# A change to a kernel

A Trainium2 kernel in Tile. Each change is traced through the code before it is run; then its result is given, and at the end why.

## The inputs

From the reference program:

~~~python
D_MODEL = 1024
BATCH = 1
SEQ = 1024
DEPTH = 1
MIX_WIDTH = D_MODEL
POOL_WIDTH = MIX_WIDTH // 2
POOL_WINDOWS = (2, 4, 8, 16)
N_POOL_GROUPS = len(POOL_WINDOWS)
POOL_GROUP_DIM = POOL_WIDTH // N_POOL_GROUPS
RET_WIDTH = MIX_WIDTH - POOL_WIDTH
RET_HEADS = 4
RET_HEAD_DIM = RET_WIDTH // RET_HEADS
RET_CHUNK = 128
ROPE_BASE = 10000.0
IN_WIDTH = POOL_WIDTH + 4 * RET_WIDTH
D_FF = 2816
EPS = 1e-6
kernel_name = "macaron_pool_retention_hybrid"
_drawn_inputs = setup_inputs
def setup_inputs(seed: int = 0) -> dict:
    key = jax.random.key(seed)
    ks = jax.random.split(key, 20)
    f32 = jnp.float32
    def nrm(k, shape, fan_in):
        return jax.random.normal(k, shape, f32) * (fan_in ** -0.5)
    def gain(k, shape):
        return 1.0 + 0.05 * jax.random.normal(k, shape, f32)
    L = DEPTH
    return {
        "x": jax.random.normal(ks[0], (BATCH, SEQ, D_MODEL), f32),
        "ffn1_norm": gain(ks[1], (L, D_MODEL)),
        "ffn1_w1": nrm(ks[2], (L, D_MODEL, D_FF), D_MODEL),
        "ffn1_w3": nrm(ks[3], (L, D_MODEL, D_FF), D_MODEL),
        "ffn1_w2": nrm(ks[4], (L, D_FF, D_MODEL), D_FF),
        "mix_norm": gain(ks[5], (L, D_MODEL)),
        "w_in": nrm(ks[6], (L, D_MODEL, IN_WIDTH), D_MODEL),
        "pool_w": nrm(ks[7], (L, N_POOL_GROUPS, POOL_GROUP_DIM, POOL_GROUP_DIM), POOL_GROUP_DIM),
        "pool_scale": gain(ks[8], (L, POOL_WIDTH)),
        "ret_norm": gain(ks[9], (L, RET_WIDTH)),
        "w_out": nrm(ks[10], (L, MIX_WIDTH, D_MODEL), MIX_WIDTH),
        "ffn2_norm": gain(ks[11], (L, D_MODEL)),
        "ffn2_w1": nrm(ks[12], (L, D_MODEL, D_FF), D_MODEL),
        "ffn2_w3": nrm(ks[13], (L, D_MODEL, D_FF), D_MODEL),
        "ffn2_w2": nrm(ks[14], (L, D_FF, D_MODEL), D_FF),
        "final_norm": gain(ks[15], (D_MODEL,)),
    }
def setup_inputs(seed=0):
    import zlib
    import numpy as np
    out = dict(_drawn_inputs(seed))
    spreads = {}
    factors = {'ret_norm': 3.411, 'ffn2_norm': 3.474}
    for name, (base, spread) in spreads.items():
        noise = np.random.default_rng([zlib.crc32(name.encode()), seed]).standard_normal(out[name].shape)
        drawn = base * np.exp(spread * noise) if base else spread * noise
        out[name] = __import__('jax').numpy.asarray(drawn.astype(out[name].dtype))
    for name, factor in factors.items():
        out[name] = (out[name] * factor).astype(out[name].dtype)
    return out
~~~

## The kernel

This version passes the check below.

~~~python
from contextlib import ExitStack
from itertools import chain
import concourse.bass as bass
import concourse.tile as tile
from concourse import mybir
from concourse._compat import with_exitstack
F32 = mybir.dt.float32
F32R = mybir.dt.float32r
AF = mybir.ActivationFunctionType
ALU = mybir.AluOpType
PSUM = bass.MemoryType.PSUM
DRAM = bass.MemoryType.DRAM
P = 128
T = 1024
D = 1024
FF = 2816
NK = D // P
NF = FF // P
HT = 512
EPS = 1e-6
HEADS = 4
WINDOWS = (2, 4, 8, 16)
CHUNKS = [list(range(a, b)) for a, b in ((0, 4), (4, 10), (10, 16), (16, 22))]
U = 512
PAD = 16
@with_exitstack
def block(ctx, tc, a):
    nc = tc.nc
    const = ctx.enter_context(tc.tile_pool(name="const", bufs=1))
    wp = ctx.enter_context(tc.tile_pool(name="wp", bufs=3))
    up = ctx.enter_context(tc.tile_pool(name="up", bufs=1))
    rp = ctx.enter_context(tc.tile_pool(name="rp", bufs=1))
    pp = ctx.enter_context(tc.tile_pool(name="pp", bufs=8, space=PSUM))
    dp = ctx.enter_context(tc.tile_pool(name="dp", bufs=1, space=DRAM))
    ones = const.tile([P, P], F32R, name="ones")
    nc.vector.memset(ones.bitcast(F32), 1.0)
    cols = const.tile([P, 40], F32, name="cols")
    g_ffn1, g_mix, g_ffn2, g_fin = (cols[:, 8 * i:8 * i + 8] for i in range(4))
    g_ret, s_pool = cols[:, 32:36], cols[:, 36:40]
    invc = const.tile([P, 16], F32, name="invc")
    def ps(n=HT):
        t = pp.tile([P, HT], F32, name="ps", tag="ps")
        return t[:, :n]
    def split(src, hi, lo, lo_eng=None):
        nc.scalar.copy(hi, src)
        (lo_eng or nc.vector).tensor_tensor(out=lo, in0=src, in1=hi.bitcast(F32), op=ALU.subtract)
    early = {}
    def fetch(*key, into=None):
        if key not in early:
            raw = wp.tile([P, U], F32, name="raw", tag="raw")
            nc.sync.dma_start(out=raw, in_=a[key[0]][key[1:]])
            early[key] = into or tuple(wp.tile([P, U], F32R, name="w" + p, tag="w" + p) for p in "hl")
            split(raw, *early[key])
    def unit(*key, then=None):
        fetch(*key)
        if then:
            fetch(*then)
        return early.pop(key)
    def mm3(out, l, r, start, stop):
        (lh, ll), (rh, rl) = l, r
        nc.tensor.matmul(out, lh, rh, start=start, stop=False)
        nc.tensor.matmul(out, ll, rh, start=False, stop=False)
        nc.tensor.matmul(out, lh, rl, start=False, stop=stop)
    def cut(pair, *idx):
        return tuple(x[idx] for x in pair)
    def halves(n=2):
        return [slice(i * T // n, (i + 1) * T // n) for i in range(n)]
    HV = halves()
    class Norm:
        def __init__(self, tmp):
            self.tmp = tmp
            self.r = rp.tile([P, T], F32, name="r", tag="r")
        def add(self, x, sl, first):
            if first:
                nc.scalar.activation(self.r[:, sl], x, AF.Square)
                return
            sq = self.tmp.tile([P, HT], F32, name="sq", tag="t0", bufs=2)[:, :sl.stop - sl.start]
            nc.scalar.activation(sq, x, AF.Square)
            nc.vector.tensor_tensor(out=self.r[:, sl], in0=self.r[:, sl], in1=sq, op=ALU.add)
        def finish(self, sl, tmp=None):
            r = self.r[:, sl]
            s = (tmp or self.tmp).tile([P, HT], F32, name="rs", tag="t1", bufs=2)[:, :sl.stop - sl.start]
            for _ in rstd(r, D, r, s):
                pass
    def rstd(sq, n, r, s, eng=nc.vector):
        w = r.shape[-1]
        def t(tag, dt=F32):
            return rp.tile([P, HT], dt, name=tag, tag=tag)[:, :w]
        hi, lo = t("n0", F32R), t("n1", F32R)
        split(sq, hi, lo)
        yield
        o = ps(w)
        nc.tensor.matmul(o, ones, hi, start=True, stop=False)
        nc.tensor.matmul(o, ones, lo, start=False, stop=True)
        v = t("n2")
        nc.vector.tensor_scalar(out=v, in0=o, scalar1=1.0 / n, scalar2=EPS, op0=ALU.mult, op1=ALU.add)
        nc.scalar.activation(r, v, AF.Abs_reciprocal_sqrt)
        eng.tensor_tensor(out=s, in0=r, in1=r, op=ALU.mult)
        eng.tensor_tensor(out=s, in0=s, in1=v, op=ALU.mult)
        eng.tensor_scalar(out=s, in0=s, scalar1=-0.5, scalar2=1.5, op0=ALU.mult, op1=ALU.add)
        eng.tensor_tensor(out=r, in0=r, in1=s, op=ALU.mult)
    def u_tile(k, pool=up):
        return tuple(pool.tile([P, T], F32R, name=f"u{p}{k}", tag=f"u{p}{k}") for p in "hl")
    def scale_split(x, gain, hi, lo):
        nc.scalar.activation(hi, x, AF.Copy, scale=gain)
        nc.vector.scalar_tensor_tensor(
            out=lo, in0=x, scalar=gain, in1=hi.bitcast(F32), op0=ALU.mult, op1=ALU.subtract
        )
    def ffn(pool, x, u, r, w13, w2, norm, done, feed=None, after=None, last=False):
        keys, at, per = [], 0, U // P
        for fbs in CHUNKS:
            keys += [(w13, fb, w, kk) for fb in fbs for kk in range(2) for w in range(2)]
            keys += [(w2, at + i) for i in range(NK * len(fbs) // per)]
            at += NK * len(fbs) // per
        follow = dict(zip(keys, keys[1:] + [after]))
        def weights(*key):
            return unit(*key, then=follow[key])
        at = 0
        for ci, fbs in enumerate(CHUNKS):
            final = last and ci == len(CHUNKS) - 1
            g = {}
            for i, fb in enumerate(fbs):
                if last and i < 4:
                    g[fb] = u_tile(i)
                else:
                    g[fb] = tuple(pool.tile([P, T], F32R, name=f"g{p}{i}", tag=f"g{p}{i}") for p in "hl")
                acc = [[ps() for _ in HV] for _ in range(2)]
                for kk in range(2):
                    for w in range(2):
                        wu = weights(w13, fb, w, kk)
                        for k in range(4):
                            kb = 4 * kk + k
                            if feed and ci == i == w == 0:
                                feed(kb)
                            st = cut(wu, slice(None), slice(k * P, k * P + P))
                            for h, sl in enumerate(HV):
                                mm3(acc[w][h], st, cut(u[kb], slice(None), sl), kb == 0, kb == NK - 1)
                    if norm:
                        norm.pop(0)()
                for h, sl in enumerate(HV):
                    s = pool.tile([P, HT], F32, name="s", tag="t0", bufs=2)
                    b = pool.tile([P, HT], F32, name="b", tag="t1", bufs=2)
                    nc.vector.tensor_tensor(out=s, in0=acc[0][h], in1=r[:, sl], op=ALU.mult)
                    nc.scalar.activation(s, s, AF.Silu)
                    nc.vector.tensor_tensor(out=b, in0=acc[1][h], in1=r[:, sl], op=ALU.mult)
                    nc.gpsimd.tensor_tensor(out=b, in0=s, in1=b, op=ALU.mult)
                    split(b, *cut(g[fb], slice(None), sl))
            tiles = [(d, fb) for d in range(NK) for fb in fbs]
            kept = {}
            def down(i):
                if i in kept:
                    return kept[i]
                if not final:
                    return weights(w2, at + i)
                if i < 3:
                    return unit(w2, at + i, then=(w2, at + i + 1) if i < 2 else None)
                if i % 2:
                    kept["u"] = u_tile(*[(4,), (5,), (6,), (7,), (0, ux)][(i - 3) // 2])
                fetch(w2, at + i, into=cut(kept["u"], slice(None), slice((i - 3) % 2 * U, (i - 3) % 2 * U + U)))
                kept[i] = unit(w2, at + i)
                return kept[i]
            runs = [[HV[0]], [slice(512, 768)], [slice(768, 1024)]] if final else [HV]
            for ri, sls in enumerate(runs):
                for i, (d, fb) in enumerate(tiles):
                    if i % per == 0:
                        wu = down(i // per)
                    if fb == fbs[0]:
                        acc = [ps(sl.stop - sl.start) for sl in sls]
                    st = cut(wu, slice(None), slice(i % per * P, i % per * P + P))
                    for o, sl in zip(acc, sls):
                        mm3(o, st, cut(g[fb], slice(None), sl), fb == fbs[0], fb == fbs[-1])
                    if fb != fbs[-1]:
                        continue
                    for o, sl in zip(acc, sls):
                        nc.vector.scalar_tensor_tensor(
                            out=x[d][:, sl], in0=o, scalar=0.5, in1=x[d][:, sl], op0=ALU.mult, op1=ALU.add
                        )
                        if ci == len(CHUNKS) - 1:
                            done(d, sl)
                    if final and (ri > 0 and d == 3 or d == NK - 1 and ri == len(runs) - 1):
                        done(None, runs[ri - 1 if d == 3 else ri][0])
            at += NK * len(fbs) // per
    h_dram = dp.tile([NK, P, T], F32, name="h_dram", tag="h_dram")
    f1 = tc.tile_pool(name="f1", bufs=1, reuse_waits="tile")
    pool = f1.__enter__()
    x = [pool.tile([P, T], F32, name=f"x{k}", tag=f"x{k}") for k in range(NK)]
    u = [u_tile(k) for k in range(NK)]
    n1 = Norm(pool)
    nc.scalar.dma_start(out=cols, in_=a["cols"])
    for sl in HV:
        nc.sync.dma_start(out=x[0][:, sl], in_=a["x"][0, :, sl])
    for k in range(1, NK):
        nc.scalar.dma_start(out=x[k], in_=a["x"][k])
    nc.scalar.dma_start(out=invc, in_=a["invc"])
    def feed1(k):
        for sl in HV:
            scale_split(x[k][:, sl], g_ffn1[:, k:k + 1], u[k][0][:, sl], u[k][1][:, sl])
    def norm1():
        for k in range(NK):
            for sl in HV:
                n1.add(x[k][:, sl], sl, k == 0)
        n1.finish(HV[0])
    um = []
    nm = [None]
    def done1(d, sl):
        if not um:
            um.extend(u_tile(k) for k in range(NK))
            nm[0] = Norm(pool)
        nc.gpsimd.dma_start(out=h_dram[d, :, sl], in_=x[d][:, sl])
        scale_split(x[d][:, sl], g_mix[:, d:d + 1], um[d][0][:, sl], um[d][1][:, sl])
        nm[0].add(x[d][:, sl], sl, d == 0)
    ffn(pool, x, u, n1.r, "f1_w13", "f1_w2", [norm1, lambda: n1.finish(HV[1])], done1, feed1, ("w_t", 3, 0))
    f1.__exit__(None, None, None)
    u, r = um, nm[0].r
    cr = tc.tile_pool(name="cr", bufs=1, reuse_waits="tile", side="right")
    cpool = cr.__enter__()
    ma = tc.tile_pool(name="ma", bufs=1, reuse_waits="tile")
    pool = ma.__enter__()
    cat = [None] * 8
    cosr = pool.tile([P, T], F32, name="cosr")
    sinr = pool.tile([P, T], F32, name="sinr")
    rcol = const.tile([P, NK], F32, name="rcol")
    r_dram = dp.tile([1, T], F32, name="r_dram", tag="r_dram")
    blks = [("w_t", b, kk) for b in (3, 2, 1, 0, 4, 8, 12, 5, 9, 13, 6, 10, 14, 7, 11, 15) for kk in range(2)]
    follow = dict(zip(blks, blks[1:] + [("w_o", 0, 1)]))
    follow["w_t", 12, 1] = ("w_v", 0, 0)
    follow["w_t", 14, 1] = ("w_v", 1, 0)
    def proj(blk, evac):
        acc = [ps() for _ in HV]
        for kk in range(2):
            wu = unit("w_t", blk, kk, then=follow["w_t", blk, kk])
            for k in range(4):
                kb = 4 * kk + k
                st = cut(wu, slice(None), slice(k * P, k * P + P))
                for h, sl in enumerate(HV):
                    mm3(acc[h], st, cut(u[kb], slice(None), sl), kb == 0, kb == NK - 1)
                if kb < NK - 1:
                    yield
        for h, sl in enumerate(HV):
            evac(sl, acc[h])
        yield
    def run(gen, n=None):
        while n is None or n > 0:
            if next(gen, run) is run:
                return
            n = None if n is None else n - 1
    def proj_v(pair):
        vh = pool.tile([P, NK, 256], F32R, name="vh", tag="vh")
        vl = pool.tile([P, NK, 256], F32R, name="vl", tag="vl")
        for t0 in (0, 4):
            acc = [ps(256) for _ in range(4)]
            for q in range(4):
                last = ("w_t", 5 + 2 * pair, 0) if t0 else ("w_v", pair, 0)
                wu = unit("w_v", pair, q, then=("w_v", pair, q + 1) if q < 3 else last)
                for kb in (2 * q, 2 * q + 1):
                    rhs = cut(wu, slice(None), slice(kb % 2 * 256, kb % 2 * 256 + 256))
                    for i, o in enumerate(acc):
                        tb = t0 + i
                        mm3(o, cut(u[kb], slice(None), slice(tb * P, tb * P + P)), rhs, kb == 0, kb == NK - 1)
            for i, o in enumerate(acc):
                tb = t0 + i
                scale_split(o, rcol[:, tb:tb + 1], vh[:, tb], vl[:, tb])
        return vh, vl
    def rope(name):
        n = 2 if name == "q" else 1
        w, bufs = (HT, 3) if name == "q" else (T, 2)
        out = [
            tuple(pool.tile([P, w], F32R, name=name + p, tag=name + p, bufs=bufs) for p in "hl") for _ in range(n)
        ]
        def evac(sl, o):
            e = pool.tile([P, HT], F32, name="e", tag="t0", bufs=2)
            f = pool.tile([P, HT], F32, name="f", tag="t1", bufs=2)
            nc.vector.tensor_tensor(out=e, in0=o, in1=cosr[:, sl], op=ALU.mult)
            nc.scalar.copy(f[0:64], o[64:128])
            nc.scalar.copy(f[64:128], o[0:64])
            nc.gpsimd.tensor_tensor(out=f, in0=f, in1=sinr[:, sl], op=ALU.mult)
            nc.gpsimd.tensor_tensor(out=e, in0=e, in1=f, op=ALU.add)
            hi, lo = cut(out[0], slice(None), sl) if n == 1 else out[sl.start // HT]
            split(e, hi, lo)
        return out, evac
    def gate():
        sg = pool.tile([P, T], F32, name="sg", tag="sg", bufs=2)
        def evac(sl, o):
            nc.vector.tensor_tensor(out=sg[:, sl], in0=o, in1=r[:, sl], op=ALU.mult)
            nc.scalar.activation(sg[:, sl], sg[:, sl], AF.Silu)
        return sg, evac
    acc, parts, decs = {}, {}, {}
    def scores(hd, h, j):
        if hd not in decs:
            decs[hd] = pool.tile([P, T], F32, name="dec", tag="dec", bufs=1)
            nc.sync.dma_start(out=decs[hd], in_=a["decay"][hd])
        q, k = qs[hd][h], ks[hd][0]
        at = max(0, j * P - h * HT)
        n, off = HT - at, h * HT + at - j * P
        s = ps(n)
        mm3(s, cut(k, slice(None), slice(j * P, j * P + P)), cut(q, slice(None), slice(at, HT)), True, True)
        e = pool.tile([P, HT], F32, name="p", tag="t0", bufs=2)[:, :n]
        ph = pool.tile([P, HT], F32R, name="ph", tag="ph", bufs=2)[:, :n]
        pl = pool.tile([P, HT], F32R, name="pl", tag="pl", bufs=2)[:, :n]
        nc.vector.tensor_tensor(out=e, in0=s, in1=decs[hd][:, off:off + n], op=ALU.mult)
        split(e, ph, pl)
        parts[hd, h, j] = (ph, pl), at
    def values(hd, h, j):
        if j == 0:
            acc[hd, h] = ps()
        p, at = parts.pop((hd, h, j))
        vs = slice(hd % 2 * P, hd % 2 * P + P)
        mm3(acc[hd, h][:, at:], cut(vs_of[hd // 2], slice(None), j, vs), p, j == 0, j == 4 * h + 3)
    def close(hd, h):
        if h == 0:
            cat[4 + hd] = tuple(cpool.tile([P, T], F32R, name=f"c{p}{hd}") for p in "hl")
        sl, o = HV[h], acc.pop((hd, h))
        sq = pool.tile([P, HT], F32, name="osq", tag="t1", bufs=2)
        ro = pool.tile([P, HT], F32, name="ro", tag="ro", bufs=1)
        nc.scalar.activation(sq, o, AF.Square)
        yield from rstd(sq, P, ro, sq, nc.vector if hd == HEADS - 1 and h else nc.gpsimd)
        nc.vector.tensor_tensor(out=ro, in0=o, in1=ro, op=ALU.mult)
        nc.vector.scalar_tensor_tensor(
            out=ro, in0=ro, scalar=g_ret[:, hd:hd + 1], in1=sgs[hd][:, sl], op0=ALU.mult, op1=ALU.mult
        )
        split(ro, *cut(cat[4 + hd], slice(None), sl))
    pool_dram = dp.tile([4, P, T], F32, name="pool_dram", tag="pool_dram")
    wpu = unit("pool_w")
    def pool_in(gi):
        w = WINDOWS[gi]
        t = pool.tile([P, PAD + T], F32, name="pu", tag="vh")
        nc.vector.memset(t[:, 0:PAD], 0.0)
        out = []
        def evac(sl, o):
            nc.vector.tensor_tensor(out=t[:, PAD + sl.start:PAD + sl.stop], in0=o, in1=r[:, sl], op=ALU.mult)
            if sl is not HV[-1]:
                return
            cur, step = t, 1
            for lv in range(gi + 1):
                nxt = pool.tile([P, PAD + T], F32, name="pw", tag=("vl", "dec")[lv % 2])
                lo = 2 << lv
                nc.vector.tensor_tensor(
                    out=nxt[:, lo:], in0=cur[:, lo:], in1=cur[:, lo - step:PAD + T - step], op=ALU.add
                )
                cur, step = nxt, step * 2
            x, s = t[:, PAD:], cur[:, PAD:]
            nc.vector.tensor_tensor(out=s[:, :w], in0=s[:, :w], in1=invc[:, :w], op=ALU.mult)
            nc.vector.tensor_tensor(out=x[:, :w], in0=s[:, :w], in1=x[:, :w], op=ALU.subtract)
            nc.vector.scalar_tensor_tensor(
                out=x[:, w:], in0=s[:, w:], scalar=1.0 / w, in1=x[:, w:], op0=ALU.mult, op1=ALU.subtract
            )
            hi, lo = tuple(pool.tile([P, T], F32R, name="e" + p, tag="k" + p, bufs=2) for p in "hl")
            split(x, hi, lo)
            out.extend((hi, lo))
        return out, evac
    def pool_out(gi, e):
        for h, sl in enumerate(HV):
            o = ps()
            mm3(o, cut(wpu, slice(None), slice(gi * P, gi * P + P)), cut(e, slice(None), sl), True, True)
            s = pool.tile([P, HT], F32, name="po", tag="t0", bufs=2)
            nc.scalar.activation(s, o, AF.Copy, scale=s_pool[:, gi:gi + 1])
            nc.gpsimd.dma_start(out=pool_dram[gi, :, sl], in_=s)
    es = {}
    begun = []
    for n, gi in enumerate((3, 2, 1, 0)):
        es[gi], ev = pool_in(gi)
        begun.append(proj(gi, ev))
        run(begun[-1], NK - 1)
        if n < 2:
            nm[0].finish(HV[n], pool)
        if n > 0:
            run(chain(*begun))
            begun = []
        if n == 1:
            nc.sync.dma_start(out=cosr, in_=a["cos"])
            nc.sync.dma_start(out=sinr, in_=a["sin"])
            nc.gpsimd.tensor_tensor(out=cosr, in0=cosr, in1=r, op=ALU.mult)
            nc.gpsimd.tensor_tensor(out=sinr, in0=sinr, in1=r, op=ALU.mult)
            nc.sync.dma_start(out=r_dram, in_=r[0:1, :])
            nc.sync.dma_start(out=rcol, in_=r_dram.rearrange("o (c p) -> p (o c)", p=P))
    qs, ks, sgs, vs_of = {}, {}, {}, {}
    def heads_proj(hd):
        qs[hd], eq = rope("q")
        yield from proj(4 + hd, eq)
        ks[hd], ek = rope("k")
        yield from proj(8 + hd, ek)
        sgs[hd], eg = gate()
        yield from proj(12 + hd, eg)
    first = heads_proj(0)
    pool_out(3, es[3])
    run(first, NK)
    pool_out(2, es[2])
    run(first, NK)
    pool_out(1, es[1])
    run(first)
    vs_of[0] = proj_v(0)
    pool_out(0, es[0])
    wo = {}
    def w_out(d, kbs, then=None):
        if d not in wo:
            wo[d] = [ps() for _ in HV], {}
        acc, wus = wo[d]
        for kb in kbs:
            if kb // 4 != wus.get("at"):
                wus["at"], wus["w"] = kb // 4, unit("w_o", d, kb // 4, then=then if kb == kbs[-1] else None)
            st = cut(wus["w"], slice(None), slice(kb % 4 * P, kb % 4 * P + P))
            first = not wus.get("begun")
            wus["begun"] = True
            for h, sl in enumerate(HV):
                mm3(acc[h], st, cut(cat[kb], slice(None), sl), first, kb == kbs[-1] and kb == order[-1])
            yield
        wus.pop("at")
    order = (4, 5, 6, 0, 1, 2, 3, 7)
    def pool_back():
        for gi in range(4):
            cat[gi] = u_tile(gi)
            for sl in HV:
                raw = wp.tile([P, U], F32, name="raw", tag="raw")
                nc.sync.dma_start(out=raw, in_=pool_dram[gi, :, sl])
                split(raw, cat[gi][0][:, sl], cat[gi][1][:, sl])
                yield
    steps = [(hd, h, j) for hd in range(HEADS) for h in range(2) for j in range(4 * (h + 1))]
    closing = []
    scores(*steps[0])
    for i, (hd, h, j) in enumerate(steps):
        if h == j == 0:
            if hd < 3:
                fill = heads_proj(hd + 1)
            else:
                back = pool_back()
                fill = chain(w_out(0, order[:3]), w_out(1, order[:3]), w_out(0, order[3:7]), w_out(1, order[3:7]))
        if i + 1 < len(steps):
            scores(*steps[i + 1])
        run(fill, 2 if hd < 3 else 1)
        if hd == 3:
            run(back, 1)
        values(hd, h, j)
        for c in closing:
            run(c)
        closing = []
        if j == 4 * h + 3:
            closing.append(close(hd, h))
            run(closing[0], 1)
            if h:
                run(fill)
                if hd == 1:
                    vs_of[1] = proj_v(1)
    fill = w_out(2, order[:7])
    run(fill, 3)
    run(closing[0])
    run(fill)
    ma.__exit__(None, None, None)
    ux = ctx.enter_context(tc.tile_pool(name="ux", bufs=1, reuse_waits="tile"))
    f2 = ctx.enter_context(tc.tile_pool(name="f2", bufs=1, reuse_waits="tile"))
    y = [f2.tile([P, 2, T], F32, name=f"y{k}", tag=f"y{k}") for k in range(NK // 2)]
    x = [y[k // 2][:, k % 2] for k in range(NK)]
    for k in range(NK):
        nc.gpsimd.dma_start(out=x[k], in_=h_dram[k])
    u = [u_tile(k, ux if k < 4 else up) for k in range(NK)]
    n2 = Norm(f2)
    for d in range(NK):
        run(w_out(d, order[7:] if d < 3 else order, ("f2_w13", 0, 0, 0) if d == NK - 1 else None))
        for h, sl in enumerate(HV):
            nc.vector.tensor_tensor(out=x[d][:, sl], in0=wo[d][0][h], in1=x[d][:, sl], op=ALU.add)
            scale_split(x[d][:, sl], g_ffn2[:, d:d + 1], u[d][0][:, sl], u[d][1][:, sl])
            n2.add(x[d][:, sl], sl, d == 0)
    cr.__exit__(None, None, None)
    pool = ctx.enter_context(tc.tile_pool(name="f3", bufs=1, reuse_waits="tile", side="right"))
    nf = [None]
    def done2(d, sl):
        if nf[0] is None:
            nf[0] = Norm(pool)
        if d is not None:
            nf[0].add(x[d][:, sl], sl, d == 0)
            return
        nf[0].finish(sl)
        for k in range(NK):
            nc.vector.scalar_tensor_tensor(
                out=x[k][:, sl], in0=x[k][:, sl], scalar=g_fin[:, k:k + 1], in1=nf[0].r[:, sl],
                op0=ALU.mult, op1=ALU.mult,
            )
            if k % 2:
                nc.sync.dma_start(out=a["out"][k - 1:k + 1, :, sl].rearrange("k p t -> p k t"), in_=y[k // 2][:, :, sl])
    ffn(pool, x, u, n2.r, "f2_w13", "f2_w2", [lambda sl=sl: n2.finish(sl) for sl in HV], done2, last=True)
def _tables(np):
    f = np.float32
    half = 64
    inv = f(1.0) / (f(10000.0) ** (np.arange(0, P, 2, dtype=f) / f(P)))
    ang = np.arange(T, dtype=f)[:, None] * inv[None, :]
    cos, sin = np.cos(ang).astype(f).T, np.sin(ang).astype(f).T
    cos2 = np.concatenate([cos, cos], 0)
    sin2 = np.concatenate([-sin, sin], 0)
    lg = np.log1p(-np.exp2(f(-5.0) - np.arange(HEADS, dtype=f))).astype(f).astype(np.float64)
    rel = np.arange(T)[None, :] - np.arange(P)[:, None]
    dec = np.exp(lg[:, None, None] * np.maximum(rel, 0)[None]) * (rel >= 0)[None] * float(P) ** -0.5
    invc = np.tile((1.0 / np.arange(1, 17)).astype(f)[None], (P, 1))
    return cos2, sin2, dec.astype(f), invc
def _arrange(np, i):
    c = np.ascontiguousarray
    def lhs(w):
        k, n = w.shape
        return c(w.reshape(2, 4, P, n // P, P).transpose(3, 0, 2, 1, 4).reshape(n // P, 2, P, U))
    def w13(w1, w3):
        return c(np.stack([lhs(w1), lhs(w3)], 1))
    def w2(w):
        b = w.reshape(NF, P, NK, P)
        out = []
        for fbs in CHUNKS:
            t = b[fbs].transpose(2, 0, 1, 3).reshape(-1, P, P)
            out.append(t.reshape(-1, 4, P, P).transpose(0, 2, 1, 3).reshape(-1, P, U))
        return c(np.concatenate(out, 0))
    w_in = i["w_in"][0]
    pool, q, k, v, g = (w_in[:, 512 * j:512 * j + 512] for j in range(5))
    wt = np.concatenate([lhs(pool), lhs(q), lhs(k), lhs(g)], 0)
    wv = v.reshape(4, 2, P, 2, 256).transpose(3, 0, 2, 1, 4).reshape(2, 4, P, U)
    colv = lambda z: z.reshape(-1, P).T
    cols = np.concatenate(
        [colv(i[n]) for n in ("ffn1_norm", "mix_norm", "ffn2_norm", "final_norm", "ret_norm", "pool_scale")], 1
    )
    cos2, sin2, dec, invc = _tables(np)
    return {
        "x": c(i["x"][0].T.reshape(NK, P, T)),
        "cols": c(cols),
        "f1_w13": w13(i["ffn1_w1"][0], i["ffn1_w3"][0]),
        "f1_w2": w2(i["ffn1_w2"][0]),
        "w_t": c(wt),
        "w_v": c(wv),
        "pool_w": c(i["pool_w"][0].transpose(1, 0, 2).reshape(P, 512)),
        "w_o": lhs(i["w_out"][0]),
        "f2_w13": w13(i["ffn2_w1"][0], i["ffn2_w3"][0]),
        "f2_w2": w2(i["ffn2_w2"][0]),
        "cos": c(cos2),
        "sin": c(sin2),
        "decay": c(dec),
        "invc": c(invc),
    }
def kernel(**inputs):
    import numpy as np
    import concourse.bacc as bacc
    from concourse.bass_utils import run_bass_kernel_spmd
    arrays = _arrange(np, {n: np.asarray(v) for n, v in inputs.items()})
    nc = bacc.Bacc("TRN2", target_bir_lowering=False, num_devices=1)
    args = {
        n: nc.dram_tensor(f"in_{n}", v.shape, mybir.dt.from_np(v.dtype), kind="ExternalInput").ap()
        for n, v in arrays.items()
    }
    args["out"] = nc.dram_tensor("out_y", (NK, P, T), F32, kind="ExternalOutput").ap()
    with tile.TileContext(nc) as tc:
        block(tc, args)
    r = run_bass_kernel_spmd(nc, [{f"in_{n}": v for n, v in arrays.items()}], core_ids=[0])
    y = r.results[0]["out_y"]
    return np.ascontiguousarray(y.reshape(D, T).T).reshape(1, T, D)
~~~

## The check

Each version is built for the chip and then run in the instruction-level simulator with its race detector on. The run must end, and the outputs must be finite and agree with the reference within bounds. A version can fail by a data race, a semaphore race, a deadlock, NaN or inf, wrong values, a read of memory that it has not written, or a refusal by the build. The simulator fills memory that was never written with NaN and refuses most reads of bytes that still belong to an earlier tile. Tile gives a tile its slot at its first write; tiles of one tag take their slots in the order in which the code first writes them, while other ready work may be reordered; a deadlock over slots is found when the kernel is built. The race detector takes semaphore waits and drains, with what follows from them, as order. Queue order serves between TensorE's matmuls and transposes, except in the row-tile case below; on another engine it does not order a compute instruction's write after an earlier compute instruction's read, whatever the distance. It also counts as data races, when nothing orders them, two engines on one PSUM bank and 32-partition quadrant, reads included; two matmuls from different row tiles of one tiling mode into one bank and quadrant; and two Pool instructions in which different Q7 cores both read or both write the same 16 partitions, the cores being counted from each operand's start partition. A wait on an engine's compute instruction covers its earlier compute instructions. Most reads of SBUF or PSUM bytes last written under another tensor's name are refused, padding included.

## Change 1, to the kernel above

~~~diff
--- before.py
+++ after.py
@@ -33,7 +33,9 @@
     pp = ctx.enter_context(tc.tile_pool(name="pp", bufs=8, space=PSUM))
     dp = ctx.enter_context(tc.tile_pool(name="dp", bufs=1, space=DRAM))
     ones = const.tile([P, P], F32R, name="ones")
-    nc.vector.memset(ones.bitcast(F32), 1.0)
+    raw = wp.tile([P, U], F32, name="raw", tag="raw")
+    nc.vector.memset(raw[:, :P], 1.0)
+    nc.scalar.copy(ones, raw[:, :P])
     cols = const.tile([P, 40], F32, name="cols")
     g_ffn1, g_mix, g_ffn2, g_fin = (cols[:, 8 * i:8 * i + 8] for i in range(4))
     g_ret, s_pool = cols[:, 32:36], cols[:, 36:40]
@@ -115,6 +117,10 @@
         follow = dict(zip(keys, keys[1:] + [after]))
         def weights(*key):
             return unit(*key, then=follow[key])
+        if feed:
+            fetch(*keys[0])
+            feed(0)
+            follow[keys[0]] = None
         at = 0
         for ci, fbs in enumerate(CHUNKS):
             final = last and ci == len(CHUNKS) - 1
@@ -130,8 +136,8 @@
                         wu = weights(w13, fb, w, kk)
                         for k in range(4):
                             kb = 4 * kk + k
-                            if feed and ci == i == w == 0:
-                                feed(kb)
+                            if feed and ci == i == w == 0 and kb < NK - 1:
+                                feed(kb + 1)
                             st = cut(wu, slice(None), slice(k * P, k * P + P))
                             for h, sl in enumerate(HV):
                                 mm3(acc[w][h], st, cut(u[kb], slice(None), sl), kb == 0, kb == NK - 1)
@@ -187,12 +193,14 @@
     u = [u_tile(k) for k in range(NK)]
     n1 = Norm(pool)
     nc.scalar.dma_start(out=cols, in_=a["cols"])
-    for sl in HV:
-        nc.sync.dma_start(out=x[0][:, sl], in_=a["x"][0, :, sl])
-    for k in range(1, NK):
-        nc.scalar.dma_start(out=x[k], in_=a["x"][k])
     nc.scalar.dma_start(out=invc, in_=a["invc"])
+    nc.sync.dma_start(out=x[0][:, HV[0]], in_=a["x"][0, :, HV[0]])
     def feed1(k):
+        if k == 0:
+            nc.sync.dma_start(out=x[0][:, HV[1]], in_=a["x"][0, :, HV[1]])
+        for n in range(1, 3) if k == 0 else (2 * k + 1, 2 * k + 2):
+            if n < NK:
+                nc.sync.dma_start(out=x[n], in_=a["x"][n])
         for sl in HV:
             scale_split(x[k][:, sl], g_ffn1[:, k:k + 1], u[k][0][:, sl], u[k][1][:, sl])
     def norm1():
@@ -225,7 +233,7 @@
     follow = dict(zip(blks, blks[1:] + [("w_o", 0, 1)]))
     follow["w_t", 12, 1] = ("w_v", 0, 0)
     follow["w_t", 14, 1] = ("w_v", 1, 0)
-    def proj(blk, evac):
+    def proj(blk, evac, late=None):
         acc = [ps() for _ in HV]
         for kk in range(2):
             wu = unit("w_t", blk, kk, then=follow["w_t", blk, kk])
@@ -234,6 +242,8 @@
                 st = cut(wu, slice(None), slice(k * P, k * P + P))
                 for h, sl in enumerate(HV):
                     mm3(acc[h], st, cut(u[kb], slice(None), sl), kb == 0, kb == NK - 1)
+                if kb == 3 and late:
+                    late()
                 if kb < NK - 1:
                     yield
         for h, sl in enumerate(HV):
@@ -267,17 +277,20 @@
         out = [
             tuple(pool.tile([P, w], F32R, name=name + p, tag=name + p, bufs=bufs) for p in "hl") for _ in range(n)
         ]
+        todo = []
         def evac(sl, o):
-            e = pool.tile([P, HT], F32, name="e", tag="t0", bufs=2)
+            e = pool.tile([P, HT], F32, name="e", tag="e", bufs=2)
             f = pool.tile([P, HT], F32, name="f", tag="t1", bufs=2)
             nc.vector.tensor_tensor(out=e, in0=o, in1=cosr[:, sl], op=ALU.mult)
             nc.scalar.copy(f[0:64], o[64:128])
             nc.scalar.copy(f[64:128], o[0:64])
             nc.gpsimd.tensor_tensor(out=f, in0=f, in1=sinr[:, sl], op=ALU.mult)
             nc.gpsimd.tensor_tensor(out=e, in0=e, in1=f, op=ALU.add)
-            hi, lo = cut(out[0], slice(None), sl) if n == 1 else out[sl.start // HT]
-            split(e, hi, lo)
-        return out, evac
+            todo.append((e, cut(out[0], slice(None), sl) if n == 1 else out[sl.start // HT]))
+        def late():
+            for e, pair in todo:
+                split(e, *pair)
+        return out, evac, late
     def gate():
         sg = pool.tile([P, T], F32, name="sg", tag="sg", bufs=2)
         def evac(sl, o):
@@ -308,17 +321,21 @@
         mm3(acc[hd, h][:, at:], cut(vs_of[hd // 2], slice(None), j, vs), p, j == 0, j == 4 * h + 3)
     def close(hd, h):
         if h == 0:
-            cat[4 + hd] = tuple(cpool.tile([P, T], F32R, name=f"c{p}{hd}") for p in "hl")
+            if hd == HEADS - 1:
+                cat[4 + hd] = u_tile(7)
+            else:
+                cat[4 + hd] = tuple(cpool.tile([P, T], F32R, name=f"c{p}{hd}") for p in "hl")
         sl, o = HV[h], acc.pop((hd, h))
-        sq = pool.tile([P, HT], F32, name="osq", tag="t1", bufs=2)
-        ro = pool.tile([P, HT], F32, name="ro", tag="ro", bufs=1)
+        eng = nc.vector if hd == HEADS - 1 and h else nc.gpsimd
+        sq, y, ro = (pool.tile([P, HT], F32, name=n, tag=n, bufs=1) for n in ("sq", "y", "ro"))
         nc.scalar.activation(sq, o, AF.Square)
-        yield from rstd(sq, P, ro, sq, nc.vector if hd == HEADS - 1 and h else nc.gpsimd)
-        nc.vector.tensor_tensor(out=ro, in0=o, in1=ro, op=ALU.mult)
         nc.vector.scalar_tensor_tensor(
-            out=ro, in0=ro, scalar=g_ret[:, hd:hd + 1], in1=sgs[hd][:, sl], op0=ALU.mult, op1=ALU.mult
+            out=y, in0=o, scalar=g_ret[:, hd:hd + 1], in1=sgs[hd][:, sl], op0=ALU.mult, op1=ALU.mult
         )
-        split(ro, *cut(cat[4 + hd], slice(None), sl))
+        yield from rstd(sq, P, ro, sq, eng)
+        eng.tensor_tensor(out=y, in0=y, in1=ro, op=ALU.mult)
+        yield
+        split(y, *cut(cat[4 + hd], slice(None), sl))
     pool_dram = dp.tile([4, P, T], F32, name="pool_dram", tag="pool_dram")
     wpu = unit("pool_w")
     def pool_in(gi):
@@ -375,12 +392,12 @@
             nc.sync.dma_start(out=rcol, in_=r_dram.rearrange("o (c p) -> p (o c)", p=P))
     qs, ks, sgs, vs_of = {}, {}, {}, {}
     def heads_proj(hd):
-        qs[hd], eq = rope("q")
+        qs[hd], eq, late = rope("q")
         yield from proj(4 + hd, eq)
-        ks[hd], ek = rope("k")
-        yield from proj(8 + hd, ek)
+        ks[hd], ek, late_k = rope("k")
+        yield from proj(8 + hd, ek, late)
         sgs[hd], eg = gate()
-        yield from proj(12 + hd, eg)
+        yield from proj(12 + hd, eg, late_k)
     first = heads_proj(0)
     pool_out(3, es[3])
     run(first, NK)
@@ -430,19 +447,18 @@
         if hd == 3:
             run(back, 1)
         values(hd, h, j)
-        for c in closing:
-            run(c)
-        closing = []
+        closing = [(due + 2, c) if due == i and not run(c, 1) else (due, c) for due, c in closing]
         if j == 4 * h + 3:
-            closing.append(close(hd, h))
-            run(closing[0], 1)
+            closing = [(i + 2, close(hd, h))] + [c for c in closing if c[0] > i]
+            run(closing[0][1], 1)
             if h:
                 run(fill)
                 if hd == 1:
                     vs_of[1] = proj_v(1)
     fill = w_out(2, order[:7])
-    run(fill, 3)
-    run(closing[0])
+    for _, c in reversed(closing):
+        run(fill, 3)
+        run(c)
     run(fill)
     ma.__exit__(None, None, None)
     ux = ctx.enter_context(tc.tile_pool(name="ux", bufs=1, reuse_waits="tile"))
@@ -451,7 +467,7 @@
     x = [y[k // 2][:, k % 2] for k in range(NK)]
     for k in range(NK):
         nc.gpsimd.dma_start(out=x[k], in_=h_dram[k])
-    u = [u_tile(k, ux if k < 4 else up) for k in range(NK)]
+    u = [u_tile(k, up if 4 <= k < 7 else ux) for k in range(NK)]
     n2 = Norm(f2)
     for d in range(NK):
         run(w_out(d, order[7:] if d < 3 else order, ("f2_w13", 0, 0, 0) if d == NK - 1 else None))
~~~

### Trace

1. The diff in order.
- `ones` is filled through a `wp` tile of tag `raw`: memset, then a ScalarE copy.
- `ffn` fetches `keys[0]` and calls `feed(0)` early; later feeds run one block ahead.
- The x loads move into `feed1`, on the sync queue.
- `proj` gains a `late` callback at `kb == 3`. `rope` holds its `e` tiles (new tag `e`, 2 buffers) and splits them in `late`.
- `close` takes `cat[7]` from `u_tile(7)`, uses tags `sq`, `y`, `ro` (1 buffer each), multiplies gain and gate in first, and gains a second `yield`.
- `heads_proj` passes the callbacks on.
- The step loop gives each closing a due index. The tail drains `reversed(closing)`.
- FFN2 takes `u[7]` from `ux`.

2. `ones`: is anything read that was not written? `nc.vector.memset(raw[:, :P], 1.0)` writes columns 0..127 and the copy reads just those. Both operands are SBUF and legal for ScalarE. Closed.

3. Feeds: is x[k] loaded, in code order, before `feed1(k)` reads it? `feed1(0)` issues x[0]'s second half, x[1] and x[2]; `feed1(1)` issues 3 and 4; `feed1(2)` issues 5 and 6; `feed1(3)` issues 7, as 8 fails `n < NK`. Each k lies behind its load. `norm1` runs at the end of kk = 0, when feeds 0..4 are done, so all eight loads stand before it. At block kb the loop calls `feed(kb + 1)`, and `u[kb]` was fed one trip earlier (`u[0]` by `feed(0)`). With `follow[keys[0]] = None`, `unit` fetches `keys[1]` when it is used. Closed.

4. Late splits: is k or q read before its split? A projection has 8 yields, so a head has 24. In the first trip of a head, step 0 takes yields 1 and 2. The q split comes at `kb == 3` of the k projection, yield 12, local step 5. The k split comes at yield 20, local step 9. The lookahead `scores(*steps[i + 1])` for the next head runs at local step 11, before that step's fill, when 22 yields are done. Both splits precede it. For head 0, `run(first)` exhausts all of it first.
The two `e` buffers hold the q halves until yield 12; the k halves come at yield 16, and are freed at yield 20. No cycle over tag `e`.

5. Tags of `close`: could a new closing need `y`, `sq`, `ro`, `n0` or `n1` while the old one still reads them? Closings start at steps 3, 11, 15, 23, 27, 35, 39, 47. With `due + 2` each but the last, which the tail finishes, gets its second part 2 steps later and its last part 4 steps later. The one from 11 ends at 15, and the list comprehension runs before the new `close` is begun. Since `run` always returns None, `not run(c, 1)` is true and spent generators stay in the list; running a spent one returns at once. The single buffers are passed on in code order.

6. PSUM: the accumulator `o` is now read only in the first part, by `AF.Square` and by the VectorE multiply, which has one PSUM input. In head 3 the two w_out pairs take 4 tiles, with one accumulator, up to two score tiles and the rstd output: 8 at most. Two readers on one bank are serialised by Tile. Closed.

7. Space in the mixer: the new tags add 2 × 2048 (`e`) + 2048 (`sq`) + 2048 (`y`) = 8192 bytes, and the pair leaving `cr` gives back 2 × 4096 = 8192. The total there is unchanged. FFN2's `ux` grows by 8 KiB in a phase whose pools come to about 197 KiB, under the roughly 208 KiB that the Trainium skill's SBUF page gives.

8. `cat[7]` in `up` slot 7: `um[7]` is last read in head 3's projections, which finish during head 2, and the first write of `cat[7]` is at step 43. FFN2's `u[7]` stands in `ux`, so it does not displace `cat[7]` while w_out still reads it. Closed.

9. Is each `cat[4 + hd]` complete before w_out reads it? Now `close` writes `cat` in its third part: `split(y, *cut(cat[4 + hd], slice(None), sl))`, after the new `yield`. For hd = 2, h = 1, the closing starts at i = 35 (head 2 covers steps 24..35) with due 37.
- i = 37: the second part runs: the rest of `rstd` and the multiply into `y`, then the yield. Due becomes 39.
- i = 39: the split writes `cat[6][:, 512:1024]`, hi and lo.

Head 3 starts at i = 36 with `fill = chain(w_out(0, order[:3]), ...)`, and `order[:3]` is (4, 5, 6). `run(fill, 1)` takes one kb per step: kb 4 at i = 36, kb 5 at i = 37, kb 6 at i = 38. At i = 38 the line `mm3(acc[h], st, cut(cat[kb], slice(None), sl), ...)` reads `cat[6]` over both HV halves.

So the second half of `cat[6]` is read at step 38 and first written at step 39. In the version before, `for c in closing: run(c)` finished the closing at i = 36, two trips ahead of the read.

10. Could Tile's ordering rescue it? Dependencies are taken in trace order, so the matmul read gets no edge to a write traced later; instead the later write waits for the read. The first half of `cat[6]` was split at step 31 (closing begun at 27), so the tile has its slot and the matmul can go ahead. Columns 512..1023 hold nothing written under this name on any schedule: either never-written NaN or an earlier pool's bytes.

11. The tail: spent closings at the back of `reversed(closing)` let `w_out(2, order[:7])` run out before the last closing; it reads cats 4, 5, 6, 0..3 and not 7, so no further fault. `cat[7]` is complete before `order[7:]` reads it.

12. Ranking: the space, slot and PSUM suspicions close. The read of `cat[6]`'s second half one step before its split is certain on every schedule and is met as the matmul reads its moving operand, before any output exists. The expected failure is a refused read of memory not written under that tensor, rather than a NaN carried to the output.

Verdict before the run: it reads memory that it has not written, or goes out of bounds (chance of passing: 4 in 100).

### Result

The version read memory that it had not written, or went out of bounds.

~~~text
RuntimeError: Attempt to read data for sbuf tensor ch2_7121 (id: 970) accessed memory that's uninitialized
~~~

## Trying a fix

Step 9 found this fault: `ch2` is the hi tile of `cat[6]`, allocated in `close(2, 0)`; columns 512..1023 are split at step 39 but read at 38. Either the split or the read must move. Delaying `cat[6]` in head 3's `w_out` pieces keeps the `due + 2` spacing.

~~~diff
--- before.py
+++ after.py
@@ -441,5 +441,5 @@
             else:
                 back = pool_back()
-                fill = chain(w_out(0, order[:3]), w_out(1, order[:3]), w_out(0, order[3:7]), w_out(1, order[3:7]))
+                fill = chain(w_out(0, order[:2]), w_out(1, order[:2]), w_out(0, order[2:7]), w_out(1, order[2:7]))
         if i + 1 < len(steps):
             scores(*steps[i + 1])
~~~

Steps 36 to 39 read only `cat[4]` and `cat[5]`; `cat[6]` is first read at step 40, after its split at 39. `cat[0]` to `cat[3]` follow at 41 to 44, complete at 37, 39, 41 and 43. The second accumulator pair opens one step earlier, still at most 8 PSUM tiles. Two more weight units pass through `wp`. What remains is a later fault in the tail or FFN2 that the refused read hid. Chance of passing: 88 in 100.

The patched version passed the check.

The pass confirms that the reordered read meets written columns in the simulator; the patched version was not run on a chip. The patch cures the fault: kb 6 comes one step after its split. The late splits and `due + 2` spacing stay. It gives up one fetch of `("w_o", d, 1)` serving kbs 4, 5 and 6 for d = 0 and 1. Closing one step apart would also mend it, with the split at 37.

## Why change 1 failed

The check's text fails a version that reads memory it has not written. Tile takes dependencies in code order, so it gives a read no edge to a write traced after it. Before the change, `for c in closing: run(c)` finished each closing but the last one step after it began; the last was finished in the tail.

A chip would be harmed (not run): by the code, the product for d = 0 takes stale bytes, and the later split never reaches it.

The trace in hindsight. One detail is false: step 11 puts the spent closings at the back of `reversed(closing)`. Each new closing is put at the front of the list, so reversed the spent ones come first, which is why the fill runs out before the last closing. Steps 9 and 10 decided the case and hold.

Other counts hold: q and k splits at yields 12 and 20 with the lookahead after 22, 8192 bytes added and given back, about 197 KiB in the second FFN phase. In step 11, seven spent closings at three yields each do exhaust the seven-block fill.

The patched version keeps the new tags, late splits, feeds and `u_tile(7)`, so its pass clears those doubts in the simulator; it settles nothing about a chip.

To carry over. When a change spreads a producer generator over more loop trips, count the trip of its last write against the trip of each consumer's first read in code order. When the consumer order is then rearranged, recount the other producers, as with `pool_back` here.
